# A change to a kernel

A Trainium2 kernel in raw Bass. Each change is traced through the code before it is run; then its result is given, and at the end why.

## The inputs

From the reference program:

~~~python
D_MODEL = 1024
BATCH = 1
SEQ = 512
DEPTH = 1
EXPAND = 2
D_MIX = EXPAND * D_MODEL
HEAD_DIM = 64
D_SSM = D_MIX // 2
D_ATT = D_MIX - D_SSM
H_SSM = D_SSM // HEAD_DIM
H_ATT = D_ATT // HEAD_DIM
SSM_GROUPS = 2
SSM_HPG = H_SSM // SSM_GROUPS
D_STATE = 128
CONV_K = 4
CONV_DIM = D_SSM + 2 * SSM_GROUPS * D_STATE
SSD_CHUNK = 128
DT_MIN = 0.001
DT_MAX = 0.1
ATT_BLOCK = 128
N_EXPERT_GROUPS = 4
EXPERTS_PER_GROUP = 8
N_EXPERTS = N_EXPERT_GROUPS * EXPERTS_PER_GROUP
D_EXPERT = D_MODEL // 4
TOP_K_IN_GROUP = 2
EPS = 1e-6
OFF_Z = 0
OFF_XBC = OFF_Z + D_SSM
OFF_DT = OFF_XBC + CONV_DIM
OFF_Q = OFF_DT + H_SSM
OFF_K = OFF_Q + D_ATT
OFF_V = OFF_K + D_ATT
OFF_F = OFF_V + D_ATT
IN_COLS = OFF_F + H_ATT
kernel_name = "hybrid_ssd_fox_hmoe"
_drawn_inputs = setup_inputs
def setup_inputs(seed: int = 0) -> dict:
    key = jax.random.key(seed)
    ks = jax.random.split(key, 24)
    f32 = jnp.float32
    nrm = lambda k, shp, sc: (jax.random.normal(k, shp, f32) * sc).astype(f32)
    gain = lambda k, shp: 1.0 + 0.05 * jax.random.normal(k, shp, f32)
    dt0 = jnp.exp(jax.random.uniform(ks[5], (DEPTH, H_SSM), f32, np.log(DT_MIN), np.log(DT_MAX)))
    return {
        "x": jax.random.normal(ks[0], (BATCH, SEQ, D_MODEL), f32),
        "norm_mix_w": gain(ks[1], (DEPTH, D_MODEL)),
        "w_in": nrm(ks[2], (DEPTH, D_MODEL, IN_COLS), D_MODEL ** -0.5),
        "conv_w": nrm(ks[3], (DEPTH, CONV_K, CONV_DIM), CONV_K ** -0.5),
        "conv_b": nrm(ks[4], (DEPTH, CONV_DIM), 0.01),
        "dt_bias": dt0 + jnp.log(-jnp.expm1(-dt0)),
        "a_log": jnp.log(jax.random.uniform(ks[6], (DEPTH, H_SSM), f32, 1.0, 16.0)),
        "d_skip": gain(ks[7], (DEPTH, H_SSM)),
        "ssm_norm_w": gain(ks[8], (DEPTH, D_SSM)),
        "q_norm_w": gain(ks[9], (DEPTH, HEAD_DIM)),
        "k_norm_w": gain(ks[10], (DEPTH, HEAD_DIM)),
        "fox_f_bias": 3.0 + 0.5 * jax.random.normal(ks[11], (DEPTH, H_ATT), f32),
        "att_out_norm_w": gain(ks[12], (DEPTH, D_ATT)),
        "w_out": nrm(ks[13], (DEPTH, D_MIX, D_MODEL), D_MIX ** -0.5),
        "norm_ffn_w": gain(ks[14], (DEPTH, D_MODEL)),
        "w_router_group": nrm(ks[15], (DEPTH, D_MODEL, N_EXPERT_GROUPS), D_MODEL ** -0.5),
        "b_router_group": nrm(ks[16], (DEPTH, N_EXPERT_GROUPS), 0.01),
        "w_router_expert": nrm(ks[17], (DEPTH, D_MODEL, N_EXPERTS), D_MODEL ** -0.5),
        "b_router_expert": nrm(ks[18], (DEPTH, N_EXPERTS), 0.01),
        "w_expert_gate": nrm(ks[19], (DEPTH, N_EXPERTS, D_MODEL, D_EXPERT), D_MODEL ** -0.5),
        "w_expert_up": nrm(ks[20], (DEPTH, N_EXPERTS, D_MODEL, D_EXPERT), D_MODEL ** -0.5),
        "w_expert_down": nrm(ks[21], (DEPTH, N_EXPERTS, D_EXPERT, D_MODEL), D_EXPERT ** -0.5),
    }
def setup_inputs(seed=0):
    import zlib
    import numpy as np
    out = dict(_drawn_inputs(seed))
    spreads = {}
    factors = {'conv_b': 4.764, 'b_router_group': 7.827, 'b_router_expert': 6.448}
    for name, (base, spread) in spreads.items():
        noise = np.random.default_rng([zlib.crc32(name.encode()), seed]).standard_normal(out[name].shape)
        drawn = base * np.exp(spread * noise) if base else spread * noise
        out[name] = __import__('jax').numpy.asarray(drawn.astype(out[name].dtype))
    for name, factor in factors.items():
        out[name] = (out[name] * factor).astype(out[name].dtype)
    return out
~~~

## The kernel

This version passes the check below. Parts that the changes do not touch are left out, as marked.

~~~python
from contextlib import ExitStack
import concourse.bass as bass
from concourse import mybir
ALU = mybir.AluOpType
ACT = mybir.ActivationFunctionType
AX = mybir.AxisListType.X
F32 = mybir.dt.float32
F32R = mybir.dt.float32r
BF16 = mybir.dt.bfloat16
I32 = mybir.dt.int32
P = 128
D = 1024
T = 512
TC = T // P
KC = D // P
H = 16
# ... lines 17 to 25 left out
NG, NEG = 4, 8
NE = NG * NEG
DE = 256
EPS = 1e-6
MASKED = -1e30
CAP = 64
# ... lines 32 to 38 stand in the diff
BLK = 512
# ... lines 40 to 57 left out
def hybrid_layer(nc, x, norm_mix_w, w_in, conv_w, conv_b, dt_bias, a_log, d_skip, ssm_norm_w, q_norm_w, k_norm_w,
# ... lines 59 to 61 left out
    x2_dram = nc.dram_tensor("x2_rows", [T, D], F32).ap()
    slots_dram = nc.dram_tensor("slots", [ROUNDS * CAP * NE, 4], I32).ap()
    slots_by_pos = slots_dram.rearrange("(s e) w -> s (e w)", e=NE)
    with ExitStack() as ctx:
# ... lines 66 to 77 left out
        def sem(name):
            if name not in sems:
                sems[name] = ctx.enter_context(nc.semaphore(name))
            return sems[name]
# ... lines 82 to 88 stand in the diff
                         [("gu0", [P, 2, 2, KC, DE], F32), ("dn0", [P, 2, 2, D], F32)]))
        m.update(overlay("region_h", 16, [("hTh", [P, KC, T], F32R)], [("ayTh", [P, KC, T], F32R)],
                         [("xg", [P, 2, D], F32), ("xgT", [P, 2, KC, P], F32)]))
# ... lines 92 to 100 left out
        m.update(overlay("region_t", 14,
# ... lines 102 to 106 left out
                         [("x2T", [P, 2, KC, P], F32), ("lg", [P, TC, NG + NE], F32), ("pick_tok01", [P, 2, 2, CAP], F32)],
                         [("pick_tok23", [P, 2, 2, CAP], F32), ("pad_k", [P, 256], F32), ("pick", [P, 2 * TC, CAP], F32),
# ... lines 109 to 116 stand in the diff
        ident, tri, stri, ones = (sb(n, [P, P]) for n in ("ident", "tri", "stri", "ones"))
# ... lines 118 to 123 left out
        brow = sb("brow", [P, 32])
# ... lines 125 to 133 stand in the diff
        aln, rs_a = (sb(n, [P, 4]) for n in ("aln", "rs_a"))
# ... lines 135 to 143 left out
        inv, gi, gm, zg, pg, m1, i1, m2, i2, e2, e21 = (m["per_token"][:, i, :] for i in range(11))
# ... lines 145 to 147 left out
        dest_i = sb("dest_i", [P, 2, TC], I32)
        pay = sb("pay", [P, 2, TC, 4], I32)
# ... lines 150 to 155 stand in the diff
        raw, wh, wl = m["raw"], m["wh"], m["wl"]
# ... lines 157 to 166 left out
        lg, E12, t12, occ = (m[n] for n in ("lg", "E12", "t12", "occ"))
        def heads(ap, n=HD):
            return ap.rearrange("p (h d) -> p h d", d=n)
        def over(ap, *shape):
            return ap.unsqueeze(len(ap.shape)).broadcast_to(list(shape))
# ... lines 172 to 251 left out
        def pick_tok(c):
            return m["pick_tok01" if c < 2 else "pick_tok23"][:, c % 2]
# ... lines 254 to 268 left out
        def down_in(eng, p, r4):
# ... lines 270 to 273 left out
            eng.wait_ge(sem(f"dn_in{b}"), (p - b) * 16 + 32 * (len(range(b, NPAIR, NDN)) + 1 - NPAIR // 2))
            return m[f"dn{b}"]
        def load_gate_up(sp, p, b, wrap=False, parts=(0, 1, 2, 3)):
# ... lines 277 to 283 left out
        def load_last_gate_up(sp):
            p = NPAIR - 1
            for part in range(2):
                rows = slice(part * KC // 2, (part + 1) * KC // 2)
                for half in range(2):
                    for which, w in ((0, w_expert_gate), (1, w_expert_up)):
                        src = w[0][p + half * NPAIR].rearrange("(p k) f -> p k f", p=P)[:, rows, :]
                        sp.dma_start(m[f"gu{p % NGU}"][:, half, which, rows, :], src).then_inc(sem(f"gu_last{part}"), 16)
        def load_down(sp, p, b, wrap=False):
            e = p % NPAIR if wrap else p
# ... lines 294 to 299 stand in the diff
            with eng.If(over_cap > 0):
                with eng.Fori(NPAIR // 4, ROUNDS * NPAIR // 4) as it:
# ... lines 302 to 305 left out
        def _(sp):
            def load_chunk(c):
                sp.dma_start(xin[:, c, :], x[c * P:(c + 1) * P, :]).then_inc(sem(f"x_in{c}"), 16)
            def load_step_weights():
                for k, (c0) in enumerate((OFF_DT, OFF_F)):
                    sp.dma_start(wdtf[:, :, k * H:(k + 1) * H],
                                 w_in[:, c0:c0 + H].rearrange("(k p) c -> p k c", p=P)).then_inc(sem("wdtf_in"), 16)
                sp.dma_start(brow[:, 0:H], dt_bias[0].partition_broadcast(P)).then_inc(sem("small_in"), 16)
                sp.dma_start(brow[:, H:], fox_f_bias[0].partition_broadcast(P)).then_inc(sem("small_in"), 16)
# ... lines 315 to 387 left out
            sp.wait_ge(sem("gate_up_done"), 1)
            load_gate_up(sp, NGU, 0, parts=(1, 3))
            for p in range(4, NPAIR + 1):
                if p > 4:
                    sp.wait_ge(sem("down_done"), p - NDN)
                    load_down(sp, p - 1, (p - 1) % NDN)
                if p - NGU < SWEPT:
                    sp.wait_ge(sem("gate_swept"), p - NGU + 1)
                    load_gate_up(sp, p, p % NGU, parts=(0, 2))
                    sp.wait_ge(sem("gate_up_done"), p - NGU + 1)
                    load_gate_up(sp, p, p % NGU, parts=(1, 3))
                    continue
                if p < NPAIR:
                    sp.wait_ge(sem("gate_up_done"), p - NGU + 1)
# ... lines 402 to 405 left out
            sp.wait_ge(sem("most_known"), 1)
            over_cap = sp.value_load(most_i[0:1, 0:1])
            with sp.If(over_cap > 0):
                sp.wait_ge(sem("gate_up_done"), NPAIR)
                sp.wait_ge(sem("down_done"), NPAIR)
                with sp.Fori(NPAIR // 2, ROUNDS * NPAIR // 2) as it:
                    for b in range(2):
                        sp.wait_ge(sem("gate_up_done"), it * 2 + (b - 1))
                        load_gate_up(sp, it * 2 + b, b, True)
# ... lines 415 to 424 stand in the diff
            def step():
                count[0] += 1
                return count[0]
# ... lines 428 to 431 left out
# ... lines 432 to 446 stand in the diff
# ... lines 447 to 449 left out
            pool.affine_select(out=mask_ssd[:], in_=mask_ssd[:], compare_op=ALU.is_ge, fill=MASKED, base=0,
                               pattern=[[1, P]], channel_multiplier=-1).then_inc(sem("pool_seq"), 1)
            pool.wait_ge(sem("pool_seq"), step())
            pool.affine_select(out=mask_att[:], in_=mask_att[:], compare_op=ALU.is_ge, fill=MASKED, base=0,
                               pattern=[[-1, P]], channel_multiplier=1).then_inc(sem("pool_seq"), 1)
# ... lines 455 to 457 left out
            for part in range(3):
                last = pool.affine_select(out=hsel[:], in_=hsel[:], compare_op=ALU.not_equal, fill=1.0, base=-32 * part,
                                          pattern=[[-1, 32]], channel_multiplier=1)
# ... lines 461 to 467 stand in the diff
            pool.iota(tok[:], [[P, TC]], base=0, channel_multiplier=1, allow_small_or_imprecise_dtypes=True)\
                .then_inc(sem("pool_seq"), 1)
            pool.wait_ge(sem("pool_seq"), step())
            for k in range(2):
                pool.tensor_scalar(tok_off[:, k, :], tok[:], float(-NO_ROW), None, ALU.add).then_inc(sem("pool_seq"), 1)
# ... lines 473 to 479 left out
            pool.memset(init[:].rearrange("p (s w) -> p s w", w=4)[:, :, 0:2], NO_ROW).then_inc(sem("pool_seq"), 1)
            pool.wait_ge(sem("pool_seq"), step())
            pool.dma_start(slots_dram[0:T * NE].rearrange("(p s) w -> p (s w)", p=P), init[:]).then_inc(sem("slots_cleared"), 16)
            pool.dma_start(slots_dram[T * NE:].rearrange("(p s) w -> p (s w)", p=P), init[:, 0:CAP * NE * 4 // P]).then_inc(sem("slots_cleared"), 16)
# ... lines 484 to 509 left out
            def sum_squares(hp):
                pool.wait_ge(sem("ay_squared"), hp + 1)
                if hp:
                    pool.wait_ge(sem("ay_summed"), hp)
                    pool.tensor_tensor(ysum[:], ysum[:], ysq[:], ALU.add).then_inc(sem("ay_summed"), 1)
# ... lines 515 to 517 left out
            pool.tensor_tensor(wr[:], wr[:], over(cvec[:, CV_FFN:CV_FFN + KC], P, KC, NG + NE), ALU.mult).then_inc(sem("wr_scaled"), 1)
            for n in range(N_SO, N_AO):
                for k in range(KC):
# ... lines 521 to 526 left out
                    if n == N_AO - 1 and k == 0:
# ... lines 528 to 534 stand in the diff
                pool.wait_ge(sem("pool_seq"), step())
            flat12 = E12[:].rearrange("p k c e -> p (k c) e")
# ... lines 537 to 540 left out
            def slots_to_dram():
                pool.wait_ge(sem("slots_cleared"), 32)
                pool.wait_ge(sem("payload_ready"), 1)
                for k in range(2):
                    for c in range(TC):
                        pool.indirect_dma_start(
                            out=slots_dram[:, :], out_offset=bass.IndirectOffsetOnAxis(ap=dest_i[:, k, c:c + 1], axis=0),
                            in_=pay[:, k, c, :], in_offset=None).then_inc(sem("slots_moved"), 16)
                pool.wait_ge(sem("slots_moved"), 16 * (2 * TC))
            def held(n):
# ... lines 551 to 577 stand in the diff
                                   slots_by_pos[bass.ds(row, CAP), bass.ds((e + half * NPAIR) * 4, 4)])\
# ... lines 579 to 581 left out
                pool.indirect_dma_start(out=m["xg"][:, j, :], out_offset=None, in_=x2_dram[:, :],
                                        in_offset=bass.IndirectOffsetOnAxis(ap=slot[:, r4, 0:1], axis=0),
                                        bounds_check=T - 1, oob_is_err=False)\
# ... lines 585 to 593 stand in the diff
                                        compute_op=ALU.add).then_inc(sem(f"rows_out{j}"), 16)
            pool.wait_ge(sem("rows_known"), 1)
            gather(0)
# ... lines 597 to 606 stand in the diff
            with pool.If(over_cap > 0):
                slots_to_dram()
                with pool.Fori(NPAIR // 4, ROUNDS * NPAIR // 4) as it:
                    for r4 in (0, 2):
                        for j in range(2):
                            gather_more(it * 4 + (r4 + j), r4 + j, it * 12 + (3 * r4 + 2 * j - 3 * NPAIR), (it // (NPAIR // 4)) * CAP)
# ... lines 613 to 619 stand in the diff
            def rstd(total, ln, r, name, width):
                lns[0] += 1
                act.activation(ln, total, ACT.Ln, bias=eps[:], scale=1.0 / width).then_inc(sem("mean_ln"), 1)
                act.wait_ge(sem("mean_ln"), lns[0])
                act.activation(r, ln, ACT.Exp, scale=-0.5).then_inc(sem(name + "_rstd"), 1)
            def high(i):
# ... lines 626 to 628 left out
                act.activation(wh[:, i % HL, :], raw[:, i % RAW, :], ACT.Copy).then_inc(sem("w_high"), 1)
# ... lines 630 to 632 left out
            def chunk_high(c):
                for half in range(2):
                    k, t = chunk_cols(c, half)
                    act.wait_ge(sem("x_mixed"), 2 * c + half + 1)
                    act.activation(xTh[:, k, t], hTf[:, k, t], ACT.Copy).then_inc(sem("xT_high"), 1)
# ... lines 638 to 837 left out
            def tokens_copy(p, j):
                act.wait_ge(sem("xg_transposed"), p + 1)
                if not isinstance(p, int) or p >= 2:
                    act.wait_ge(sem("gate_up_done"), p - 1)
# ... lines 842 to 844 left out
            def gate(p, j, rms):
                act.wait_ge(sem("gate_up_done"), p + 1)
# ... lines 847 to 857 stand in the diff
                rows_scale(p, r4 % 2, slot[:, r4, 2:3].bitcast(F32))
# ... lines 859 to 862 left out
            for p in range(NPAIR):
                if p < AHEAD:
# ... lines 865 to 877 stand in the diff
                pe.wait_ge(sem(f"x_in{c}"), 16)
                if c >= 2:
                    pe.wait_ge(sem("xT_low"), 2 * c - 2)
                for k in range(KC):
                    last = pe.transpose(chunk_banks(c)[k // 4][:, k % 4 * P:(k % 4 + 1) * P], xin[:, c, k * P:(k + 1) * P], ident[:])
# ... lines 883 to 889 stand in the diff
                last.then_inc(sem("rstd_rows"), 1)
# ... lines 891 to 943 left out
            def small_sums():
# ... lines 945 to 949 left out
# ... lines 950 to 963 stand in the diff
# ... lines 964 to 1153 left out
            def ranks(c):
                pe.wait_ge(sem("occupied"), c + 1)
# ... lines 1156 to 1162 stand in the diff
                for later in range(c + 1, TC - 1):
                    last = pe.matmul(rank_columns(later), ones[:], occ[:, c, :], start=False, stop=False, skip_group_check=True)
                last.then_inc(sem("ranks_done"), 1)
# ... lines 1166 to 1203 left out
# ... lines 1204 to 1213 stand in the diff
                for half in range(2):
                    last = pe.matmul(ps[0][half * CAP:(half + 1) * CAP, 0:2 * NPAIR].rearrange("p (w e) -> p w e", w=2), pick[:, i, :],
# ... lines 1216 to 1226 stand in the diff
            def gate_up(p, r4):
# ... lines 1228 to 1233 left out
                if isinstance(p, int) and p < SWEPT:
                    for which in range(2):
                        cols = slice(which * DE, (which + 1) * DE)
# ... lines 1237 to 1241 left out
                        last.then_inc(sem("gate_up_done" if which else "gate_swept"), 1)
# ... lines 1243 to 1252 left out
                last.then_inc(sem("gate_up_done"), 1)
# ... lines 1254 to 1260 left out
            def down(p, r4):
                j = r4 % 2
# ... lines 1263 to 1270 stand in the diff
                            r = slice(half * CAP, (half + 1) * CAP)
                            at = q * P + half * CAP
                            last = pe.matmul(ps[6 + nb][r, :], m["hidT"][:, j, at:at + CAP], dn[:, half, q, nb * BLK:(nb + 1) * BLK],
                                             start=(q == 0), stop=(q == 1))
                last.then_inc(sem("down_done"), 1)
            def expert_more(p, r4):
                tokens_transpose(p, r4 % 2)
# ... lines 1278 to 1285 stand in the diff
                hid_transpose(p)
# ... lines 1287 to 1293 left out
        def _(dve):
            count = [0]
            def step():
                count[0] += 1
                return count[0]
            dve.memset(eps[:], EPS).then_inc(sem("eps_set"), 1)
            dve.wait_ge(sem("eps_set"), 1)
            dve.memset(up[:, :, 0:3], 0.0).then_inc(sem("dve_seq"), 1)
            dve.wait_ge(sem("dve_seq"), step())
# ... lines 1303 to 1314 left out
            dve.tensor_copy(cvec[:, 0:KC], ps[7][:, 0:KC]).then_inc(sem("dve_seq"), 1)
            dve.wait_ge(sem("dve_seq"), step())
# ... lines 1317 to 1356 left out
            dve.tensor_copy(cvec[:, KC:], ps[4][:, KC:CV_N]).then_inc(sem("dve_seq"), 1)
            dve.wait_ge(sem("dve_seq"), step())
            dve.scalar_tensor_tensor(out=qkw[:], in0=cvec[:, CV_Q:CV_Q + 1], scalar=HD ** -0.5, in1=cvec[:, CV_K:CV_K + 1],
                                     op0=ALU.mult, op1=ALU.mult).then_inc(sem("dve_seq"), 1)
            dve.wait_ge(sem("dve_seq"), step())
# ... lines 1362 to 1365 left out
                                  brow[:].unsqueeze(1).broadcast_to([P, 2, 32]), ALU.add).then_inc(sem("dve_seq"), 1)
                last = step()
            dve.wait_ge(sem("dve_seq"), last)
            dve.tensor_scalar(u[:, :, H:], u[:, :, H:], -1.0, None, ALU.mult).then_inc(sem("dve_seq"), 1)
            dve.wait_ge(sem("dve_seq"), step())
# ... lines 1371 to 1376 left out
            dve.reciprocal(rw[:], w1[:]).then_inc(sem("dve_seq"), 1)
            dve.wait_ge(sem("dve_seq"), step())
            dve.scalar_tensor_tensor(out=cor[:], in0=w1[:], scalar=-1.0, in1=ew[:], op0=ALU.add, op1=ALU.subtract)\
                .then_inc(sem("dve_seq"), 1)
            dve.wait_ge(sem("dve_seq"), step())
            dve.tensor_tensor(cor[:], cor[:], rw[:], ALU.mult).then_inc(sem("dve_seq"), 1)
            dve.wait_ge(sem("dve_seq"), step())
            dve.wait_ge(sem("dt_acts"), 3)
            dve.tensor_tensor(sp[:], ab[:], cor[:], ALU.subtract).then_inc(sem("dve_seq"), 1)
            dve.wait_ge(sem("dve_seq"), step())
            dve.scalar_tensor_tensor(out=sp[:], in0=u[:], scalar=0.0, in1=sp[:], op0=ALU.max, op1=ALU.add)\
                .then_inc(sem("dve_seq"), 1)
            dve.wait_ge(sem("dve_seq"), step())
# ... lines 1390 to 1392 left out
                .then_inc(sem("dve_seq"), 1)
            dve.wait_ge(sem("dve_seq"), step())
# ... lines 1395 to 1399 left out
            dve.tensor_copy(cum[:], ps[7][:, 0:P].rearrange("p (c h) -> p c h", c=TC)).then_inc(sem("dve_seq"), 1)
            dve.wait_ge(sem("dve_seq"), step())
            dve.tensor_copy(tot[:], ps[7][:, P:2 * P].rearrange("p (c h) -> p c h", c=TC)).then_inc(sem("dve_seq"), 1)
            dve.wait_ge(sem("dve_seq"), step())
            for c in range(TC - 1):
                dve.tensor_tensor(cum[:, c + 1:, H:], cum[:, c + 1:, H:],
                                  tot[:, c:c + 1, H:].broadcast_to([P, TC - 1 - c, H]), ALU.add).then_inc(sem("dve_seq"), 1)
                dve.wait_ge(sem("dve_seq"), step())
            dve.tensor_scalar(cum[:, :, H:], cum[:, :, H:], -1.0, None, ALU.mult).then_inc(sem("dve_seq"), 1)
            dve.wait_ge(sem("dve_seq"), step())
            dve.tensor_scalar(ncum[:], cum[:, :, 0:H], -1.0, None, ALU.mult).then_inc(sem("dve_seq"), 1)
            dve.wait_ge(sem("dve_seq"), step())
            dve.tensor_tensor(res[:, :, 0:H], tot[:, :, 0:H], cum[:, :, 0:H], ALU.subtract).then_inc(sem("ends_known"), 1)
            dve.wait_ge(sem("ends_known"), 1)
            dve.tensor_copy(cb3[:, :, 0:32], cum[:]).then_inc(sem("dve_seq"), 1)
            dve.wait_ge(sem("dve_seq"), step())
            dve.tensor_tensor(u[:], cum[:], cb3[:, :, 0:32], ALU.subtract).then_inc(sem("dve_seq"), 1)
            dve.wait_ge(sem("dve_seq"), step())
            dve.tensor_copy(cb3[:, :, 32:64], u[:]).then_inc(sem("dve_seq"), 1)
            dve.wait_ge(sem("dve_seq"), step())
            dve.tensor_tensor(u[:], u[:], cb3[:, :, 32:64], ALU.subtract).then_inc(sem("dve_seq"), 1)
            dve.wait_ge(sem("dve_seq"), step())
# ... lines 1422 to 1433 left out
                    .then_inc(sem("dve_seq"), 1)
                dve.wait_ge(sem("dve_seq"), step())
# ... lines 1436 to 1438 left out
                        ins.then_inc(sem("dve_seq"), 1)
                        dve.wait_ge(sem("dve_seq"), step())
# ... lines 1441 to 1497 left out
                        .then_inc(sem("dve_seq"), 1)
                    dve.wait_ge(sem("dve_seq"), step())
# ... lines 1500 to 1543 left out
                dve.reciprocal(rinv[:, pair], rsum[:, pair]).then_inc(sem("dve_seq"), 1)
                dve.wait_ge(sem("dve_seq"), step())
# ... lines 1546 to 1601 left out
                ins.then_inc(sem("dve_seq"), 1)
                dve.wait_ge(sem("dve_seq"), step())
# ... lines 1604 to 1629 left out
                dve.wait_ge(sem("ranks_done"), c + 1)
# ... lines 1631 to 1670 left out
            dve.tensor_tensor(gex[:], lg[:, :, 0:NG], over(gm, P, TC, NG), ALU.subtract).then_inc(sem("router_exponents"), 1)
            dve.tensor_tensor(e2, m2, m1, ALU.subtract).then_inc(sem("router_exponents"), 1)
            done(dve.tensor_tensor(pick[:], iota[:].unsqueeze(1).broadcast_to([P, 2 * TC, CAP]),
# ... lines 1674 to 1679 stand in the diff
            dve.wait_ge(sem("router_exps"), 2)
            done(dve.tensor_reduce(zg, gex[:], AX, ALU.add))
# ... lines 1682 to 1684 left out
            gates = pay[:, :, :, 2].bitcast(F32)
            done(dve.tensor_tensor(gates[:, 0, :], inv, pg, ALU.mult))
# ... lines 1687 to 1700 stand in the diff
                if not isinstance(p, int) or p >= 2:
                    dve.wait_ge(sem("gate_up_done"), p - 1)
# ... lines 1703 to 1705 left out
                dve.wait_ge(sem("gate_silu"), p + 1)
                if not isinstance(p, int) or p >= 1:
                    dve.wait_ge(sem("hid_transposed"), p)
                dve.scalar_tensor_tensor(out=m["hid"][:], in0=ps[j][:, DE:], scalar=rms, in1=m["sg"][:], op0=ALU.mult, op1=ALU.mult)\
                    .then_inc(sem("hid_done"), 1)
            def hidT_store(p, j):
                dve.wait_ge(sem("hid_transposed"), p + 1)
# ... lines 1713 to 1723 stand in the diff
                hidT_store(p, r4 % 2)
                rows_scale(p, r4 % 2, slot[:, r4, 2:3].bitcast(F32))
# ... lines 1726 to 1738 stand in the diff
_INS = ["x", "norm_mix_w", "w_in", "conv_w", "conv_b", "dt_bias", "a_log", "d_skip", "ssm_norm_w", "q_norm_w", "k_norm_w",
# ... lines 1740 to 1756 left out
~~~

## The check

Each version is built for the chip and then run in the instruction-level simulator with its race detector on. The run must end, and the outputs must be finite and agree with the reference within bounds. A version can fail by a data race, a semaphore race, a deadlock, NaN or inf, wrong values, a read of memory that it has not written, or a refusal by the build. The simulator fills memory that was never written with NaN and refuses most reads of bytes that still belong to an earlier tile.

## Change 1, to the kernel above

~~~diff
--- before.py
+++ after.py
@@ -32,7 +32,7 @@
 NPAIR = NE // 2
 TURN = 8
 ROUNDS = T // CAP + 1
-NGU, NDN = 3, 4
+NGU, NDN, NXG = 3, 4, 3
 AHEAD = 12
 SWEPT = 2
 NO_ROW = 4 * T
@@ -82,7 +82,7 @@
         m = {}
         m.update(overlay("region_w", 52,
                          [("raw", [P, RAW, BLK], F32), ("wh", [P, HL, BLK], F32R), ("wl", [P, HL, BLK], F32R)],
-                         [("dn1", [P, 2, 2, D], F32), ("gu1", [P, 2, 2, KC, DE], F32)]))
+                         [("dn1", [P, 2, 2, D], F32), ("gu1", [P, 2, 2, KC, DE], F32), ("xg2", [P, D], F32)]))
         m.update(overlay("region_qk", 48,
                          [("xin", [P, TC, D], F32), ("hTf", [P, KC, T], F32), ("xTh", [P, KC, T], F32R)],
                          [("qT", [P, KC, T], F32), ("kT", [P, KC, T], F32), ("X", [P, TC, D], F32)],
@@ -109,8 +109,9 @@
                           ("vals", [P, 2 * TC, 2, NE], F32)],
                          [("pad_r", [P, 5, T], F32), ("per_token", [P, 11, TC], F32), ("goh", [P, TC, NG], F32), ("gex", [P, TC, NG], F32),
                           ("desc", [P, NE], F32), ("E12", [P, 2, TC, NE], F32), ("t12", [P, 2, TC, NE], F32), ("occ", [P, TC, NE], F32)],
-                         [("sg", [P, DE], F32), ("hid", [P, DE], F32), ("hidT", [P, 2, DE], F32), ("yrow", [P, 2, D], F32),
-                          ("slot_rows", [P, NPAIR], I32), ("slot_scale", [P, 2, NPAIR], F32), ("slot", [P, 4, 4], I32)],
+                         [("sg", [P, DE], F32), ("hid", [P, DE], F32), ("hidT", [P, 2, DE], F32), ("yrow", [P, 2, D], F32), ("pad_l", [P, 244], F32),
+                          ("slot_rows", [P, NPAIR], I32), ("first_rows", [P, NPAIR], I32), ("second_rows", [P, NPAIR], I32), ("holds_first", [P, NPAIR], F32), ("first_away", [P, NPAIR], F32),
+                          ("slot_scale", [P, 2, NPAIR], F32), ("slot", [P, 4, 4], I32)],
                          ))
         m.update(overlay("region_z", 16, [("zs", [P, TC, D], F32)], [("dn3", [P, 2, 2, D], F32)]))
         zs = m["zs"]
@@ -125,9 +126,9 @@
         alog, dskip = sb("alog", [P, H]), sb("dskip", [P, H])
         rbias = sb("rbias", [P, NG + NE])
         m.update(overlay("region_d", 3, [(n, [P, TC, 32], F32) for n in ("sp", "lf", "cum", "tot")]
-                         + [(n, [P, TC, H], F32) for n in ("ncum", "ecum", "dte", "etot")], [("turn", [P, NE], F32)]))
+                         + [(n, [P, TC, H], F32) for n in ("ncum", "ecum", "dte", "etot")], [("turn", [P, NE], F32), ("E_first", [P, 2, TC, NE], F32), ("is_first", [P, 2, TC], F32)]))
         sp, lf, cum, tot, ncum, ecum, dte, etot = (m[n] for n in ("sp", "lf", "cum", "tot", "ncum", "ecum", "dte", "etot"))
-        turn = m["turn"]
+        turn, E_first, is_first = m["turn"], m["E_first"], m["is_first"]
         ea = sb("ea", [P, H])
         ssq, rln, rx = (sb(n, [P, 4]) for n in ("ssq", "rln", "rx"))
         yss, yln, rs_s = (sb(n, [P, 4]) for n in ("yss", "yln", "rs_s"))
@@ -150,6 +151,7 @@
         most = sb("most", [P, 1])
         most_i = sb("most_i", [P, 1], I32)
         slot_rows, slot_scale = m["slot_rows"], m["slot_scale"]
+        first_rows, second_rows, holds_first, first_away = m["first_rows"], m["second_rows"], m["holds_first"], m["first_away"]
         slot = m["slot"]
         spare = sb("spare", [1, 1])
         ps = [ctx.enter_context(nc.psum_tensor(f"bank{i}", [P, 512], F32)) for i in range(8)]
@@ -294,6 +296,16 @@
             for half in range(2):
                 src = w_expert_down[0][bass.ds(e + half * NPAIR, 1)].rearrange("e (p k) n -> p (e k n)", p=P)
                 sp.dma_start(m[f"dn{b}"][:, half, :, :].rearrange("p k n -> p (k n)"), src).then_inc(sem(f"dn_in{b}"), 16)
+        def token_rows(p):
+            return m["xg"][:, p % NXG, :] if p % NXG < 2 else m["xg2"][:]
+        def has_first(p):
+            return p % NEG != NEG - 1
+        def has_second(p):
+            return p % NEG != 0
+        def landed(p):
+            return 16 * sum(has_first(q) + has_second(q) for q in range(p % 2, p + 1, 2))
+        def landed_before(p, j):
+            return landed(p - 2) if isinstance(p, int) else (p - j) * 8 + (landed(NPAIR - 1) - 8 * NPAIR)
         def more_experts(eng, expert):
             eng.wait_ge(sem("most_known"), 1)
             over_cap = eng.value_load(most_i[0:1, 0:1])
@@ -415,10 +427,10 @@
                         sp.wait_ge(sem("down_done"), it * 2 + (b - 1))
                         load_down(sp, it * 2 + b, b, True)
                 for j in range(2):
-                    sp.wait_ge(sem(f"rows_out{j}"), 16 * (ROUNDS * NPAIR // 2))
+                    sp.wait_ge(sem(f"rows_out{j}"), 16 * ((ROUNDS - 1) * NPAIR // 2) + landed(NPAIR - 1))
             sp.wait_ge(sem("out_stored"), 16 * TC)
             for j in range(2):
-                sp.wait_ge(sem(f"rows_out{j}"), 16 * (NPAIR // 2))
+                sp.wait_ge(sem(f"rows_out{j}"), landed(NPAIR - 2 + j))
         @block.gpsimd
         def _(pool):
             count = [0]
@@ -432,15 +444,14 @@
             pool.memset(ident[:], 0.0).then_inc(sem("pool_seq"), 1)
             pool.wait_ge(sem("pool_seq"), step())
             pool.affine_select(out=ident[:], in_=ident[:], compare_op=ALU.not_equal, fill=1.0, base=0,
-                               pattern=[[-1, P]], channel_multiplier=1).then_inc(sem("const_ident"), 1)
-            pool.memset(ones[:], 1.0).then_inc(sem("const_ones"), 1)
+                               pattern=[[-1, P]], channel_multiplier=1).then_inc(sem("consts"), 1)
+            pool.memset(ones[:], 1.0).then_inc(sem("consts"), 1)
             lows(0, HL)
-            pool.wait_ge(sem("const_ident"), 1)
-            pool.wait_ge(sem("const_ones"), 1)
+            pool.wait_ge(sem("consts"), 2)
             pool.affine_select(out=tri[:], in_=ones[:], compare_op=ALU.is_ge, fill=0.0, base=0,
-                               pattern=[[1, P]], channel_multiplier=-1).then_inc(sem("const_masks"), 1)
+                               pattern=[[1, P]], channel_multiplier=-1).then_inc(sem("consts"), 1)
             pool.affine_select(out=stri[:], in_=ones[:], compare_op=ALU.is_gt, fill=0.0, base=0,
-                               pattern=[[1, P]], channel_multiplier=-1).then_inc(sem("const_masks"), 1)
+                               pattern=[[1, P]], channel_multiplier=-1).then_inc(sem("consts"), 1)
             pool.tensor_copy(ident_b[:], ident[:]).then_inc(sem("pool_seq"), 1)
             pool.wait_ge(sem("pool_seq"), step())
             pool.memset(mask_ssd[:], 0.0).then_inc(sem("pool_seq"), 1)
@@ -461,7 +472,7 @@
                 if part < 2:
                     last.then_inc(sem("pool_seq"), 1)
                     pool.wait_ge(sem("pool_seq"), step())
-            last.then_inc(sem("const_masks"), 1)
+            last.then_inc(sem("consts"), 1)
             pool.iota(iota[:], [[1, CAP]], base=0, channel_multiplier=0, allow_small_or_imprecise_dtypes=True)\
                 .then_inc(sem("pool_seq"), 1)
             pool.wait_ge(sem("pool_seq"), step())
@@ -528,7 +539,7 @@
                         sum_squares(NHP - 1)
             lows(KC * 13 + HL, NSLOT)
             pool.tensor_scalar(turn[:].rearrange("p (r v) -> p r v", v=TURN), iota[:, 0:TURN].unsqueeze(1).broadcast_to([P, NE // TURN, TURN]),
-                               1.0 / P, None, ALU.mult).then_inc(sem("turn_set"), 1)
+                               1.0 / P, None, ALU.mult).then_inc(sem("consts"), 1)
             pool.wait_ge(sem("f_rstd"), TC)
             for k in range(2):
                 pool.tensor_copy(pay[:, k, :, 3].bitcast(F32), rf[:]).then_inc(sem("pool_seq"), 1)
@@ -551,27 +562,32 @@
                 pool.wait_ge(sem("pool_seq"), n + count[0])
                 pool.tensor_tensor(spare[0:1, 0:1], ones[0:1, 0:1], ones[0:1, 0:1], ALU.mult).then_inc(sem("pool_seq"), 1)
             def gather(p):
-                j = p % 2
-                if p >= 2:
-                    pool.wait_ge(sem("xg_transposed"), p - 1)
-                pool.indirect_dma_start(out=m["xg"][:, j, :], out_offset=None, in_=x2_dram[:, :],
+                if p >= NXG:
+                    pool.wait_ge(sem("y_front"), p - NXG + 1)
+                    pool.wait_ge(sem("y_back"), p - NXG + 1)
+                pool.indirect_dma_start(out=token_rows(p), out_offset=None, in_=x2_dram[:, :],
                                         in_offset=bass.IndirectOffsetOnAxis(ap=slot_rows[:, p:p + 1], axis=0),
-                                        bounds_check=T - 1, oob_is_err=False).then_inc(sem(f"xg_in{j}"), 16)
+                                        bounds_check=T - 1, oob_is_err=False).then_inc(sem(f"xg_in{p % NXG}"), 16)
             def scatter(p):
                 j = p % 2
                 if p:
-                    pool.wait_ge(sem(f"rows_out{1 - j}"), (p + j) * 8)
-                pool.wait_ge(sem("y_scaled_act"), p + 1)
-                pool.wait_ge(sem("y_scaled_dve"), p + 1)
-                pool.indirect_dma_start(out=out[:, :], out_offset=bass.IndirectOffsetOnAxis(ap=slot_rows[:, p:p + 1], axis=0),
-                                        in_=m["yrow"][:, j, :], in_offset=None, bounds_check=T - 1, oob_is_err=False,
-                                        compute_op=ALU.add).then_inc(sem(f"rows_out{j}"), 16)
+                    pool.wait_ge(sem(f"rows_out{1 - j}"), landed(p - 1))
+                pool.wait_ge(sem("y_front"), p + 1)
+                pool.wait_ge(sem("y_back"), p + 1)
+                if has_first(p):
+                    pool.indirect_dma_start(out=out[:, :], out_offset=bass.IndirectOffsetOnAxis(ap=first_rows[:, p:p + 1], axis=0),
+                                            in_=m["yrow"][:, j, :], in_offset=None, bounds_check=T - 1, oob_is_err=False)\
+                        .then_inc(sem(f"rows_out{j}"), 16)
+                if has_second(p):
+                    pool.indirect_dma_start(out=out[:, :], out_offset=bass.IndirectOffsetOnAxis(ap=second_rows[:, p:p + 1], axis=0),
+                                            in_=m["yrow"][:, j, :], in_offset=None, bounds_check=T - 1, oob_is_err=False,
+                                            compute_op=ALU.add).then_inc(sem(f"rows_out{j}"), 16)
             def gather_more(p, r4, n, row):
                 j, e = r4 % 2, p % NPAIR
                 pool.wait_ge(sem("xg_transposed"), p - 1)
-                pool.wait_ge(sem(f"rows_out{j}"), (p - j) * 8)
-                pool.wait_ge(sem("y_scaled_act"), p - 1)
-                pool.wait_ge(sem("y_scaled_dve"), p - 1)
+                pool.wait_ge(sem(f"rows_out{j}"), landed_before(p, j))
+                pool.wait_ge(sem("y_front"), p)
+                pool.wait_ge(sem("y_back"), p)
                 held(n)
                 for half in range(2):
                     pool.dma_start(slot[half * CAP:(half + 1) * CAP, r4, :],
@@ -585,9 +601,9 @@
                     .then_inc(sem(f"xg_in{j}"), 16)
             def scatter_more(p, r4, n):
                 j = r4 % 2
-                pool.wait_ge(sem(f"rows_out{1 - j}"), (p + j) * 8)
-                pool.wait_ge(sem("y_scaled_act"), p + 1)
-                pool.wait_ge(sem("y_scaled_dve"), p + 1)
+                pool.wait_ge(sem(f"rows_out{1 - j}"), (p + j) * 8 + (landed(NPAIR - 1) - 8 * NPAIR))
+                pool.wait_ge(sem("y_front"), p + 1)
+                pool.wait_ge(sem("y_back"), p + 1)
                 held(n)
                 pool.indirect_dma_start(out=out[:, :], out_offset=bass.IndirectOffsetOnAxis(ap=slot[:, r4, 1:2], axis=0),
                                         in_=m["yrow"][:, j, :], in_offset=None, bounds_check=T - 1, oob_is_err=False,
@@ -597,10 +613,10 @@
             gather(1)
             pool.wait_ge(sem("out_stored"), 16 * TC)
             gather(2)
-            gather(3)
+            pool.wait_ge(sem("rows_known"), 3)
             for p in range(NPAIR):
-                if p + 4 < NPAIR:
-                    gather(p + 4)
+                if p + NXG < NPAIR:
+                    gather(p + NXG)
                 scatter(p)
             pool.wait_ge(sem("most_known"), 1)
             over_cap = pool.value_load(most_i[0:1, 0:1])
@@ -613,7 +629,7 @@
                         for j in range(2):
                             scatter_more(it * 4 + (r4 + j), r4 + j, it * 12 + (3 * r4 + 4 + j - 3 * NPAIR))
                 for j in range(2):
-                    pool.wait_ge(sem(f"rows_out{j}"), 16 * (ROUNDS * NPAIR // 2))
+                    pool.wait_ge(sem(f"rows_out{j}"), 16 * ((ROUNDS - 1) * NPAIR // 2) + landed(NPAIR - 1))
         @block.scalar
         def _(act):
             lns = [0]
@@ -847,11 +863,16 @@
                 if not isinstance(p, int) or p >= 1:
                     act.wait_ge(sem("hid_done"), p)
                 act.activation(m["sg"][:], ps[j][:, 0:DE], ACT.Silu, scale=rms).then_inc(sem("gate_silu"), 1)
+            def keep_first(p):
+                if p == 0:
+                    act.wait_ge(sem("rows_known"), 3)
+                act.wait_ge(sem("xg_transposed"), p + 1)
+                act.activation(token_rows(p), token_rows(p), ACT.Copy, scale=holds_first[:, p:p + 1]).then_inc(sem("first_kept"), 1)
             def rows_scale(p, j, gates):
                 act.wait_ge(sem("down_done"), p + 1)
                 if not isinstance(p, int) or p >= 2:
-                    act.wait_ge(sem(f"rows_out{j}"), (p - j) * 8)
-                act.activation(m["yrow"][:, j, 0:BLK], ps[6][:], ACT.Copy, scale=gates).then_inc(sem("y_scaled_act"), 1)
+                    act.wait_ge(sem(f"rows_out{j}"), landed_before(p, j))
+                act.activation(m["yrow"][:, j, 0:BLK], ps[6][:], ACT.Copy, scale=gates).then_inc(sem("y_front"), 1)
             def expert_more(p, r4):
                 tokens_copy(p, r4 % 2)
                 gate(p, r4 % 2, slot[:, r4, 3:4].bitcast(F32))
@@ -865,13 +886,16 @@
                     gate(p + 1, (p + 1) % 2, slot_scale[:, 1, p + 1:p + 2])
                 if p < NPAIR - 2:
                     tokens_copy(p + 2, p % 2)
-                rows_scale(p, p % 2, slot_scale[:, 0, p:p + 1])
+                if has_first(p):
+                    keep_first(p)
+                else:
+                    rows_scale(p, p % 2, slot_scale[:, 0, p:p + 1])
                 if AHEAD <= p < NPAIR - 1:
                     gate(p + 1, (p + 1) % 2, slot_scale[:, 1, p + 1:p + 2])
             more_experts(act, expert_more)
         @block.tensor
         def _(pe):
-            pe.wait_ge(sem("const_ident"), 1)
+            pe.wait_ge(sem("consts"), 1)
             pe.wait_ge(sem("vec_in"), 16)
             pe.transpose(ps[7][:, 0:KC], vecs[0:KC, :], ident[0:KC, 0:KC]).then_inc(sem("cvec_done"), 1)
             def chunk_transpose(c):
@@ -883,7 +907,7 @@
                     if k % 4 == 3:
                         last.then_inc(sem("x_turned"), 1)
             def rstd_rows():
-                pe.wait_ge(sem("const_ones"), 1)
+                pe.wait_ge(sem("consts"), 2)
                 for c in range(TC):
                     pe.wait_ge(sem("rstd_diag"), c + 1)
                     last = pe.matmul(ps[4][:, c * P:(c + 1) * P], ones[:], m["sq"][:, c * P:(c + 1) * P], start=True, stop=True)
@@ -950,14 +974,14 @@
                 last.then_inc(sem("dtf_rows"), 1)
             def small_cums():
                 pe.wait_ge(sem("logs_known"), 1)
-                pe.wait_ge(sem("const_masks"), 2)
-                pe.wait_ge(sem("const_ones"), 1)
+                pe.wait_ge(sem("consts"), 4)
+                pe.wait_ge(sem("consts"), 2)
                 flat = lf[:].rearrange("p c h -> p (c h)")
                 pe.matmul(ps[7][:, 0:P], tri[:], flat, start=True, stop=True)
                 pe.matmul(ps[7][:, P:2 * P], ones[:], flat, start=True, stop=True).then_inc(sem("cums_done"), 1)
             def small_rows():
                 pe.wait_ge(sem("parts_known"), 1)
-                pe.wait_ge(sem("const_masks"), 3)
+                pe.wait_ge(sem("consts"), 5)
                 for c in range(TC):
                     last = pe.transpose(ps[5][0:96, :].bitcast(BF16)[:, c * P:(c + 1) * P], cb3[:, c, :], ident_b[:])
                 last.then_inc(sem("crow_done"), 1)
@@ -1156,7 +1180,7 @@
                 if 0 < c < TC - 1:
                     pe.wait_ge(sem("placed"), c)
                 if c == 0:
-                    pe.wait_ge(sem("turn_set"), 1)
+                    pe.wait_ge(sem("consts"), 6)
                     for later in range(TC - 1):
                         pe.matmul(rank_columns(later), ones[:], turn[:], start=(later == 0), stop=False, skip_group_check=True)
                 last = pe.matmul(rank_columns(c), stri[:], occ[:, c, :], start=False, stop=True, skip_group_check=True)
@@ -1204,10 +1228,13 @@
             ranks(3)
             slot_tokens(2)
             slot_tokens(3).then_inc(sem("slots_done"), 1)
-            pe.matmul(ps[6][:, 2 * NE:3 * NE], ones[:], turn[:], start=True, stop=False)
+            pe.wait_ge(sem("rows_known"), 2)
             for c in range(TC):
-                last = pe.matmul(ps[6][:, 2 * NE:3 * NE], ones[:], occ[:, c, :], start=False, stop=(c == TC - 1))
-            last.then_inc(sem("ranks_done"), 1)
+                for k in range(2):
+                    for half in range(2):
+                        last = pe.matmul(ps[7][half * CAP:(half + 1) * CAP, 0:NPAIR], pick_tok(c)[:, k, :],
+                                         E_first[:, k, c, half * NPAIR:(half + 1) * NPAIR], start=(c == 0 and k == 0), stop=(c == TC - 1 and k == 1))
+            last.then_inc(sem("slots_done"), 1)
             pe.wait_ge(sem("vals_dve"), 1)
             pe.wait_ge(sem("vals_pool"), 1)
             for i in range(2 * TC):
@@ -1216,11 +1243,16 @@
                                      vals[:, i, :, half * NPAIR:(half + 1) * NPAIR], start=(i == 0), stop=(i == 2 * TC - 1))
             last.then_inc(sem("slots_done"), 1)
             def tokens_transpose(p, j):
-                pe.wait_ge(sem(f"xg_in{j}"), (p - j) * 8 + 16)
+                if isinstance(p, int):
+                    pe.wait_ge(sem(f"xg_in{p % NXG}"), 16 * (p // NXG + 1))
+                    tokens = token_rows(p)
+                else:
+                    pe.wait_ge(sem(f"xg_in{j}"), (p - j) * 8 + (16 * len(range(j, NPAIR, NXG)) + 16 - 8 * NPAIR))
+                    tokens = m["xg"][:, j, :]
                 if not isinstance(p, int) or p >= 1:
                     pe.wait_ge(sem("xgT_act"), p)
                     pe.wait_ge(sem("xgT_dve"), p)
-                rows = m["xg"][:, j, :].rearrange("t (p k) -> t k p", k=KC)
+                rows = tokens.rearrange("t (p k) -> t k p", k=KC)
                 for k in range(KC):
                     last = pe.transpose(ps[2 + k // 4][:, (k % 4) * P:(k % 4 + 1) * P], rows[:, k, :], ident[:])
                 last.then_inc(sem("xg_transposed"), 1)
@@ -1263,8 +1295,8 @@
                 pe.wait_ge(sem("hidT_stored"), p + 1)
                 dn = down_in(pe, p, r4)
                 if not isinstance(p, int) or p >= 1:
-                    pe.wait_ge(sem("y_scaled_act"), p)
-                    pe.wait_ge(sem("y_scaled_dve"), p)
+                    pe.wait_ge(sem("y_front"), p)
+                    pe.wait_ge(sem("y_back"), p)
                 for nb in range(2):
                     for q in range(2):
                         for half in range(2):
@@ -1278,8 +1310,14 @@
                 gate_up(p, r4)
                 hid_transpose(p)
                 down(p, r4)
+            def totals():
+                pe.matmul(ps[6][:, 2 * NE:3 * NE], ones[:], turn[:], start=True, stop=False)
+                for c in range(TC):
+                    last = pe.matmul(ps[6][:, 2 * NE:3 * NE], ones[:], occ[:, c, :], start=False, stop=(c == TC - 1))
+                last.then_inc(sem("ranks_done"), 1)
             tokens_transpose(0, 0)
             gate_up(0, 0)
+            totals()
             for p in range(NPAIR):
                 if p < AHEAD:
                     gate_up(p + 1, p + 1)
@@ -1674,6 +1712,12 @@
                                    over(place[:].rearrange("p k c -> p (k c)"), P, 2 * TC, CAP), ALU.is_equal))
             dve.wait_ge(sem("slots_done"), 1)
             dve.tensor_scalar(slot_rows[:], ps[5][:, 0:NPAIR], float(NO_ROW), None, ALU.add).then_inc(sem("rows_known"), 1)
+            dve.tensor_tensor(is_first[:, 0, :], i1, i2, ALU.is_gt).then_inc(sem("dve_seq"), 1)
+            dve.tensor_tensor(is_first[:, 1, :], i2, i1, ALU.is_gt).then_inc(sem("dve_seq"), 1)
+            step()
+            dve.wait_ge(sem("dve_seq"), step())
+            dve.tensor_tensor(E_first[:].rearrange("p k c e -> p (k c) e"), E12[:].rearrange("p k c e -> p (k c) e"),
+                              over(is_first[:].rearrange("p k c -> p (k c)"), P, 2 * TC, NE), ALU.mult).then_inc(sem("rows_known"), 1)
             for k, at in ((0, i1), (1, i2)):
                 dve.tensor_scalar(eid[:, k, :], at, -1.0, float(NE), ALU.mult, ALU.add).then_inc(sem("dve_seq"), 1)
                 step()
@@ -1687,14 +1731,10 @@
             done(dve.tensor_tensor(gates[:, 1, :], e2, gates[:, 0, :], ALU.mult))
             dve.tensor_tensor(vals[:, :, 0, :], E12[:].rearrange("p k c e -> p (k c) e"), over(gates.rearrange("p k c -> p (k c)"), P, 2 * TC, NE),
                               ALU.mult).then_inc(sem("vals_dve"), 1)
-            dve.wait_ge(sem("slots_done"), 2)
+            dve.wait_ge(sem("slots_done"), 3)
             dve.tensor_copy(slot_scale[:].rearrange("p w e -> p (w e)"), ps[0][:, 0:2 * NPAIR]).then_inc(sem("scales_in_slots"), 1)
             dve.scalar_tensor_tensor(out=dest_i[:], in0=place[:], scalar=float(NE), in1=eid[:], op0=ALU.mult, op1=ALU.add)\
                 .then_inc(sem("payload_ready"), 1)
-            dve.wait_ge(sem("ranks_done"), TC + 1)
-            dve.tensor_reduce(most[:], ps[6][:, 2 * NE:3 * NE], AX, ALU.max).then_inc(sem("dve_seq"), 1)
-            dve.wait_ge(sem("dve_seq"), step())
-            dve.tensor_copy(most_i[:], most[:]).then_inc(sem("most_known"), 1)
             dve.wait_ge(sem("scales_in_slots"), 1)
             def tokens_copy(p, j):
                 dve.wait_ge(sem("xg_transposed"), p + 1)
@@ -1713,11 +1753,34 @@
                 if not isinstance(p, int) or p >= 2:
                     dve.wait_ge(sem("down_done"), p - 1)
                 dve.tensor_copy(m["hidT"][:, j, :], ps[4][:, 0:DE]).then_inc(sem("hidT_stored"), 1)
+            def rows_split():
+                dve.tensor_scalar(first_rows[:], ps[7][:, 0:NPAIR], float(NO_ROW), None, ALU.add).then_inc(sem("dve_seq"), 1)
+                dve.tensor_scalar(holds_first[:], ps[7][:, 0:NPAIR], 0.0, None, ALU.is_lt).then_inc(sem("dve_seq"), 1)
+                dve.tensor_scalar(first_away[:], ps[7][:, 0:NPAIR], 0.0, float(NO_ROW), ALU.is_lt, ALU.mult).then_inc(sem("dve_seq"), 1)
+                step()
+                step()
+                dve.wait_ge(sem("dve_seq"), step())
+                dve.scalar_tensor_tensor(out=second_rows[:], in0=ps[5][:, 0:NPAIR], scalar=float(NO_ROW), in1=first_away[:],
+                                         op0=ALU.add, op1=ALU.add).then_inc(sem("rows_known"), 1)
+            def most_slots():
+                dve.wait_ge(sem("ranks_done"), TC + 1)
+                dve.tensor_reduce(most[:], ps[6][:, 2 * NE:3 * NE], AX, ALU.max).then_inc(sem("dve_seq"), 1)
+                dve.wait_ge(sem("dve_seq"), step())
+                dve.tensor_copy(most_i[:], most[:]).then_inc(sem("most_known"), 1)
+            def rows_finish(p, j, gates):
+                dve.wait_ge(sem("down_done"), p + 1)
+                dve.wait_ge(sem("first_kept"), sum(has_first(q) for q in range(p + 1)))
+                if p >= 2:
+                    dve.wait_ge(sem(f"rows_out{j}"), landed_before(p, j))
+                for nb in range(2):
+                    cols = slice(nb * BLK, (nb + 1) * BLK)
+                    dve.scalar_tensor_tensor(out=m["yrow"][:, j, cols], in0=ps[6 + nb][:], scalar=gates, in1=token_rows(p)[:, cols],
+                                             op0=ALU.mult, op1=ALU.add).then_inc(sem("y_back" if nb else "y_front"), 1)
             def rows_scale(p, j, gates):
                 dve.wait_ge(sem("down_done"), p + 1)
                 if not isinstance(p, int) or p >= 2:
-                    dve.wait_ge(sem(f"rows_out{j}"), (p - j) * 8)
-                dve.tensor_scalar(m["yrow"][:, j, BLK:], ps[7][:], gates, None, ALU.mult).then_inc(sem("y_scaled_dve"), 1)
+                    dve.wait_ge(sem(f"rows_out{j}"), landed_before(p, j))
+                dve.tensor_scalar(m["yrow"][:, j, BLK:], ps[7][:], gates, None, ALU.mult).then_inc(sem("y_back"), 1)
             def expert_more(p, r4):
                 tokens_copy(p, r4 % 2)
                 gated(p, r4 % 2, slot[:, r4, 3:4].bitcast(F32))
@@ -1726,13 +1789,18 @@
             tokens_copy(0, 0)
             tokens_copy(1, 1)
             gated(0, 0, slot_scale[:, 1, 0:1])
+            rows_split()
+            most_slots()
             for p in range(NPAIR):
                 hidT_store(p, p % 2)
                 if p < AHEAD:
                     gated(p + 1, (p + 1) % 2, slot_scale[:, 1, p + 1:p + 2])
                 if p < NPAIR - 2:
                     tokens_copy(p + 2, p % 2)
-                rows_scale(p, p % 2, slot_scale[:, 0, p:p + 1])
+                if has_first(p):
+                    rows_finish(p, p % 2, slot_scale[:, 0, p:p + 1])
+                else:
+                    rows_scale(p, p % 2, slot_scale[:, 0, p:p + 1])
                 if AHEAD <= p < NPAIR - 1:
                     gated(p + 1, (p + 1) % 2, slot_scale[:, 1, p + 1:p + 2])
             more_experts(dve, expert_more)
~~~

### Trace

1. The hunks in order.
- NXG = 3.
- `xg2` [P, D] joins the second layer of region_w.
- region_t's last layer gains `pad_l` and four 16-wide row tiles.
- region_d gains `E_first` and `is_first`.
- Helpers `token_rows`, `has_first`, `has_second`, `landed`, `landed_before` are added.
- SP's final waits on `rows_out` use `landed`.
- `const_ident`, `const_ones`, `const_masks`, `turn_set` become `consts`.
- Pool: three gather buffers; `scatter` splits into a plain write and an accumulate; `y_scaled_*` become `y_front`/`y_back`.
- ACT: `keep_first`; in the loop over NPAIR, `rows_scale` only where `has_first` is false.
- PE: `E_first` matmuls into ps[7]; totals into ps[6] move after `gate_up(0, 0)`; new `xg_in` counts.
- DVE: `is_first`, `E_first`, `rows_split`, `most_slots`, `rows_finish`.

2. Space. region_w's second layer: dn1 16384 + gu1 32768 + xg2 4096 = 53248 = 52 KiB exactly. region_t's last layer: sg 1024, hid 1024, hidT 2048, yrow 8192 end at 12288; pad_l 976 gives 13264; five row tiles of 64, from 13280, end at 13600; slot_scale 128 and slot 64 end at 13792, under 14336. region_d: 128 + 1024 + 32 = 1184, under 3072. All fit, with no new region.

3. Does the later `totals()` read an overwritten `occ`? In its layer pad_r is 10240, per_token 176, goh 64 (from 10432), gex 64, desc 128, E12 1024, t12 1024, so `occ` is 12736 to 13248. The last layer has only `pad_l` there, and `slot_rows` starts at 13280. `turn` is 0 to 128 in region_d and `E_first` starts at 128. Closed.

4. Does `E_first` overwrite live data? It covers bytes of `sp`, `lf` and the start of `cum`. DVE writes it after `slots_done` 1, downstream of the router, of x2, and so of both mixers that used those tiles. Its inputs i1, i2 and E12 come from DVE's earlier work; two increments and two `step()` calls precede its read of `is_first`.

5. `pick_tok` is now read after `slots_done` 1. `pick` was already written while slot_tokens could still be reading. `vals` is written by DVE after `slots_done` 1, before the new matmuls need have ended. `pick_tok01` sits at 8192 + 576 = 8768 to 9792. `vals` follows pick_tok23, pad_k, pick (4096 bytes) and a tile line left out, so its offset cannot be formed. This remains a small uncertainty. `sg` covers `pick_tok23`, but ACT writes it after `gate_up_done` 1, behind these matmuls in PE order.

6. The split into first and second. `eid` is NE - i, so `i1 > i2` means that pick 0 has the lower expert number. Both picks lie in one group of NEG = 8, and pair p holds experts p and p + 16, so the lower expert has the lower p. `has_first` is false at p = 7, 15 and `has_second` at 0, 8: the last expert of a group is never first, the first never second. ps[7] holds tok - NO_ROW where the slot is its token's first, else 0. Hence first_rows = tok or 2048; second_rows = tok, 2048 for an empty slot, or tok + 2048 for a first. The bound T - 1 drops the latter two.
A first slot writes x2 + gate*y over x2; the second adds. If the first choice overflows CAP, its row keeps the stored x2 and later rounds add. The algebra holds.

7. Do the two DMAs of one `scatter` collide in `out`? Nothing orders them. One names firsts, the other seconds; the two halves of a pair belong to different groups, and an expert holds a token once, so the row sets are disjoint. The Trainium skill's DMA page warns that an accumulate beside another access of the same bytes loses writes; no byte is shared here. Between pairs, `rows_out{1 - j}` >= `landed(p - 1)` orders first before second. Only a detector taking the whole of `out` per indirect DMA would object; that cannot be decided from the lines.

8. Counts. landed(14): eight even pairs, 16 transfers less those missing at 0 and 8, gives 224. landed(15): less those at 7 and 15, also 224. p = 2 waits landed(0) = 16, the single first transfer. p = 16 in the overflow loop: 16*8 + (224 - 128) = 224. scatter_more at p = 17, j = 1: 18*8 + 96 = 240, i.e. one more. End: 16*64 + 224. Both DMAs of a scatter share a semaphore, but every wait asks for the sum of both.
xg_in: p = 15 waits 16*6 on xg_in0; p = 16 then waits 128 + 96 + 16 - 128 = 112; p = 17 on xg_in1 waits 96 after five gathers. All agree.

9. Buffer reuse. gather(3) into slot 0 waits `y_front` and `y_back` >= 1, which follow DVE's reads of token_rows(0), themselves after `keep_first` through `first_kept`. `keep_first` writes in place after `xg_transposed` p + 1, thus after PE's read and the gather. gather(2) into `xg2` comes after `out_stored` 16*TC, behind all w_out products that read `wl`.
Empty slots keep old bytes: is xg2 written everywhere? It is the region's last 4 KiB. The first layer is raw, wh and wl, whose RAW and HL lines are left out; other regions such as region_h and region_z are sized exactly, which suggests that `wl` reaches 52 KiB. Then the bytes are finite, scaled by 0 and dropped.

10. Semaphore order. In the loop over NPAIR `y_front` is raised by DVE, and by ACT at 7 and 15. ACT at p = 7 waits `down_done` 8; down(7) waits `y_front` 7. DVE at p = 8 waits `down_done` 9; down(8) waits `y_front` 8. Every increment is chained, so no wait can be met by a wrong one. `consts` is raised by Pool alone: ident 1, ones 2, tri 3, stri 4, hsel 5, turn 6, and waits 1, 2, 4, 5, 6 match. A wait for 1 while two Pool instructions are open: the Trainium skill's GpSimd page says that an instruction completes when all eight cores are done, and that each core starts instruction N+1 after its share of N, so the first cannot complete after the second.

11. Deadlock? PE waits `rows_known` 2, which DVE gives with only `slots_done` 1 behind it. DVE waits `slots_done` 3, which PE gives before expert 0. `rows_split` follows gated(0), needing gathers 0 and 1, issued before Pool's wait for `rows_known` 3. `most_slots` waits `ranks_done` 5, given after gate_up(0), before down(0). In trip p, tokens_copy(p + 2) needs gather(p + 2), which needs only expert p - 1. gather_more(17) waits expert 16, which does not need 17. No cycle.

12. PSUM. ps[7] is read by `rows_split`, ps[6] by `most_slots`; down(0) overwrites both after `hidT_stored` 1, which DVE raises after waiting out those reads on `dve_seq`. The ps[7] start flags fall on halves in different quadrants. rows_finish reads PSUM as one input, with SBUF `token_rows`; ACT's Copy with a [P, 1] scale is already used. All are legal forms.

13. No fault stands. The riskiest new access is the plain scatter beside the accumulate into `out`; it closes on disjoint rows from `second_rows`' `first_away` term, and pair to pair on `landed(p - 1)`. What remains is the hidden offset of `vals`, the fill of `xg2`, and how coarsely indirect writes are tracked. The forecast is a pass.

Verdict before the run: it passes the check (chance of passing: 77 in 100).

### Result

The version passed the check.

## Why change 1 passed

A near version failed with a data race:

~~~text
RaceCondition: Single-core race (core 0)
WRITE(s_sg) without proper synchronization with prior op READ(s_pick_tok23) which is PE instruction #2541, but this WRITE is only synchronized with PE instructions through #2531.
Prior Instruction I-5875 :  PE Matmult out=[dt.float32@bank7_set+32768:[[512, 64], [1, 16]]] in=[dt.float32@s_E_first_set+80:[[256, 128], [1, 16]], dt.float32@s_pick_tok23_set:[[256, 128], [1, 64]]] start_tensor_calc=False stop_tensor_calc=False tile_size=(128, 64) tile_position=(0, 64) 
[cut]
~~~

From that version to this one (the hunks that bear on the fault; 4 others are left out):

~~~diff
--- before.py
+++ after.py
@@ -1229,8 +1229,11 @@
             slot_tokens(2)
             slot_tokens(3).then_inc(sem("slots_done"), 1)
-            pe.matmul(ps[6][:, 2 * NE:3 * NE], ones[:], turn[:], start=True, stop=False)
+            pe.wait_ge(sem("rows_known"), 2)
             for c in range(TC):
-                last = pe.matmul(ps[6][:, 2 * NE:3 * NE], ones[:], occ[:, c, :], start=False, stop=(c == TC - 1))
-            last.then_inc(sem("ranks_done"), 1)
+                for k in range(2):
+                    for half in range(2):
+                        last = pe.matmul(ps[7][half * CAP:(half + 1) * CAP, 0:NPAIR], pick_tok(c)[:, k, :],
+                                         E_first[:, k, c, half * NPAIR:(half + 1) * NPAIR], start=(c == 0 and k == 0), stop=(c == TC - 1 and k == 1))
+            last.then_inc(sem("slots_done"), 1)
             pe.wait_ge(sem("vals_dve"), 1)
             pe.wait_ge(sem("vals_pool"), 1)
@@ -1308,15 +1311,12 @@
                 hid_transpose(p)
                 down(p, r4)
-            def split_rows():
-                pe.wait_ge(sem("rows_known"), 2)
+            def totals():
+                pe.matmul(ps[6][:, 2 * NE:3 * NE], ones[:], turn[:], start=True, stop=False)
                 for c in range(TC):
-                    for k in range(2):
-                        for half in range(2):
-                            last = pe.matmul(ps[7][half * CAP:(half + 1) * CAP, 0:NPAIR], pick_tok(c)[:, k, :],
-                                             E_first[:, k, c, half * NPAIR:(half + 1) * NPAIR], start=(c == 0 and k == 0), stop=(c == TC - 1 and k == 1))
-                last.then_inc(sem("slots_done"), 1)
+                    last = pe.matmul(ps[6][:, 2 * NE:3 * NE], ones[:], occ[:, c, :], start=False, stop=(c == TC - 1))
+                last.then_inc(sem("ranks_done"), 1)
             tokens_transpose(0, 0)
             gate_up(0, 0)
-            split_rows()
+            totals()
             for p in range(NPAIR):
                 if p < AHEAD:
~~~

The easiest place to break was the overlay of `sg` on `pick_tok23`. Both start their layers of region_t and hold 1024 bytes, so they share bytes 0 to 1024. ACT writes `sg` once `act.wait_ge(sem("gate_up_done"), p + 1)` is met, that is, at 1 for pair 0. Every PE read of `pick_tok23` must therefore stand before the increment that `gate_up(0, 0)` raises.

The passing version puts the `E_first` matmuls, behind `pe.wait_ge(sem("rows_known"), 2)`, straight after the `slot_tokens` calls and so ahead of `gate_up(0, 0)`. Only `totals()` follows it, reading `turn` and `occ`. `occ` lies at 12736 to 13248, under `pad_l`.

The near version ran the same matmuls in `split_rows()` after `gate_up(0, 0)`. Its message names that pair: the write of `s_sg` against a PE matmul into bank 7 reading `s_pick_tok23` and `s_E_first`, PE instruction #2541, while the write is ordered only through #2531. The wait on `gate_up_done` covers PE instructions up to its increment and none after it. The message and the code give this rule.

On a chip. No chip run of this version is shown, and a pass in the simulator leaves that open.

The trace in hindsight. The forecast was right. Step 5 decided it: `sg` covers `pick_tok23`, and ACT writes it "behind these matmuls in PE order".

Step 5 also has a false statement. Its "(4096 bytes)" holds as the sum of `pick_tok23`, `pad_k` and `pick`; `pick` alone is 8 × 64 × 4, or 2048. "a tile line left out, so its offset cannot be formed": the first line of that diff hunk is `vals`, directly after the `pick` line, so `vals` starts at 1024 + 1024 + 2048 = 4096 and ends at 6144. It misses `pick_tok01` (8768 to 9792) and `pick_tok23`, so that doubt, kept in step 13, closes on the printed code.

Step 9 guessed at `RAW` and `HL`. The pass settles for the simulator the fill of `xg2` and the tracking of indirect writes to `out` in step 7.

To carry over. When matmuls that read an overlaid tile are moved on PE, find the first writer of the bytes' next tile and the PE increment it waits for, directly or through another engine; where that wait alone orders the two, the reads must stand before that increment in PE order, or the writer must wait for a later one.
